# A change to a kernel

A Trainium2 kernel in raw Bass. Each change is traced through the code before it is run; then its result is given, and at the end why.

## The inputs

From the reference program:

~~~python
D_MODEL = 1024
BATCH = 1
SEQ = 2048
DEPTH = 1
GRID_W = 64
FNET_GROUPS = 4
FNET_GROUP_DIM = 128
FNET_WIDTH = FNET_GROUPS * FNET_GROUP_DIM
NA_HEADS = 8
NA_HEAD_DIM = 64
NA_WIDTH = NA_HEADS * NA_HEAD_DIM
NA_ROW_WIN = 8
NA_COL_WIN = 16
RPB_ROWS = 2 * NA_ROW_WIN - 1
RPB_COLS = 2 * NA_COL_WIN - 1
N_BRANCHES = 2
IN_WIDTH = FNET_WIDTH + 3 * NA_WIDTH + N_BRANCHES * D_MODEL
D_FF = 2816
CONV_W = 3
RMS_EPS = 1e-6
kernel_name = "fnet_natten_gated_hybrid_encoder"
_drawn_inputs = setup_inputs
def setup_inputs(seed: int = 0) -> dict:
    key = jax.random.key(seed)
    ks = jax.random.split(key, 16)
    f32 = jnp.float32
    L, D = DEPTH, D_MODEL
    nrm = lambda k, shape, scale: jax.random.normal(k, shape, f32) * scale
    return {
        "x": jax.random.normal(ks[0], (BATCH, SEQ, D), f32),
        "norm1_g": 1.0 + nrm(ks[1], (L, D), 0.05),
        "w_in": nrm(ks[2], (L, D, IN_WIDTH), D ** -0.5),
        "b_gate": nrm(ks[3], (L, N_BRANCHES, D), 0.1),
        "rpb": nrm(ks[4], (L, NA_HEADS, RPB_ROWS, RPB_COLS), 0.5),
        "w_fa": nrm(ks[5], (L, FNET_WIDTH, D), FNET_WIDTH ** -0.5),
        "w_nb": nrm(ks[6], (L, NA_WIDTH, D), NA_WIDTH ** -0.5),
        "w_out": nrm(ks[7], (L, D, D), D ** -0.5),
        "norm2_g": 1.0 + nrm(ks[8], (L, D), 0.05),
        "w_up": nrm(ks[9], (L, D, 2 * D_FF), D ** -0.5),
        "conv_w": nrm(ks[10], (L, CONV_W, 2 * D_FF), CONV_W ** -0.5),
        "conv_b": nrm(ks[11], (L, 2 * D_FF), 0.02),
        "w_down": nrm(ks[12], (L, D_FF, D), D_FF ** -0.5),
        "final_g": 1.0 + nrm(ks[13], (D,), 0.05),
    }
def setup_inputs(seed=0):
    import zlib
    import numpy as np
    out = dict(_drawn_inputs(seed))
    spreads = {}
    factors = {'b_gate': 3.641, 'conv_b': 4.155}
    for name, (base, spread) in spreads.items():
        noise = np.random.default_rng([zlib.crc32(name.encode()), seed]).standard_normal(out[name].shape)
        drawn = base * np.exp(spread * noise) if base else spread * noise
        out[name] = __import__('jax').numpy.asarray(drawn.astype(out[name].dtype))
    for name, factor in factors.items():
        out[name] = (out[name] * factor).astype(out[name].dtype)
    return out
~~~

## The kernel

This version passes the check below. Parts that the changes do not touch are left out, as marked.

~~~python
from contextlib import ExitStack
import numpy as np
import concourse.bass as bass
from concourse import mybir
F32 = mybir.dt.float32
F32R = mybir.dt.float32r
BF16 = mybir.dt.bfloat16
ALU = mybir.AluOpType
ACT = mybir.ActivationFunctionType
AX = mybir.AxisListType
P = 128
D = 1024
SEQ = 2048
KD = D // P
NTOK = SEQ // P
BLK = 512
NBLK = SEQ // BLK
TPB = BLK // P
GRID_W = 64
FNET_GROUPS, FNET_DIM = 4, 128
FNET_W = FNET_GROUPS * FNET_DIM
HEADS, HEAD_DIM = 8, 64
NA_W = HEADS * HEAD_DIM
ROW_WIN, COL_WIN = 8, 16
D_FF = 2816
EPS = 1e-6
BANKS = 8
QR, QC = 8, 16
def f32(ap):
    return ap.bitcast(F32)
SPLIT = ((0, 0), (0, 1), (1, 0))
def at_least(engine, sem, value):
    if value > 0:
        engine.wait_ge(sem, value)
class Pool:
    def __init__(self, nc, ctx, tag):
        self.nc, self.ctx, self.tag = nc, ctx, tag
    def sb(self, name, shape, dt=F32):
        return self.ctx.enter_context(self.nc.sbuf_tensor(f"{self.tag}_{name}", shape, dt))
    def banks(self):
        return self.ctx.enter_context(self.nc.psum_tensor(f"{self.tag}_psum", [P, BANKS, BLK], F32))
    def sem(self, name):
        return self.ctx.enter_context(self.nc.semaphore(f"{self.tag}_{name}"))
    def sems(self, name, n):
        return [self.sem(f"{name}{i}") for i in range(n)]
KEPT = 4
LOW = 2 * KD * BLK + 2 * KEPT * KD * P
def kept_tokens(low):
    return low[:, 0:2 * KD * BLK].rearrange("p (a k t) -> p a k t", a=2, k=KD)
def kept_weights(low):
    return low[:, 2 * KD * BLK:LOW].rearrange("p (a s k q) -> p a s k q", a=2, s=KEPT, k=KD)
def raw_queries(raw):
    return (raw[:, i * SEQ:(i + 1) * SEQ].rearrange("p (r c) -> p r c", c=GRID_W) for i in range(2))
ROWS = SEQ // GRID_W
KR, KC = 16, 32
TI, TJ = ROWS // QR, GRID_W // QC
ROW0 = [min(max(QR * i - ROW_WIN // 2, 0), ROWS - KR) for i in range(TI)]
COL0 = [min(max(QC * j - COL_WIN // 2, 0), GRID_W - KC) for j in range(TJ)]
KIND = [0, 1, 1, 2]
KINDS = 3
NEAR_R, REL_R, REL_C = 31, 46, 64
PAD_R, PAD_C = 8, 16
# ... lines 63 to 69 stand in the diff
ROW_PIECES = (
    ((0, 3, 0, KR, BASE_R[0] - (QR - 1)), (3, QR, ROW_WIN, KR, BASE_R[0] - (QR - 1)), (3, QR, 0, ROW_WIN, NEAR_R)),
    ((0, QR, 0, KR, BASE_R[1] - (QR - 1)),),
    ((3, QR, 0, KR, BASE_R[2] - (QR - 1)), (0, 3, 0, ROW_WIN, BASE_R[2] - (QR - 1)), (0, 3, ROW_WIN, KR, NEAR_R - ROW_WIN)),
)
NEG = -1.0e30
def input_phase(nc, const_in, step, steps, low, raw, x, w_in, norm_g, b_gate, eye, rpb, mask, u_out, qT_out, v_out, kT_out, gT_out, gate_w,
                padded, shifted):
    RAW, STAGES, XS = 2, 4, 2
    with ExitStack() as ctx:
        m = Pool(nc, ctx, "in")
        hA = m.sb("hA", [P, 2, KD, SEQ - BLK], F32R)
        w = m.sb("w", [P, 2, 2, KD, P], F32R)
        hB, keep = kept_tokens(low), kept_weights(low)
        wraw = raw[:, 0:RAW * D].rearrange("p (i k q) -> p i k q", i=RAW, k=KD)
        stage = raw[:, RAW * D:RAW * D + STAGES * BLK].rearrange("p (i t) -> p i t", i=STAGES)
        xt = m.sb("xt", [P, XS, D])
        square = m.sb("square", [P, D], BF16)
        ident = m.sb("ident", [P, P])
        gain = m.sb("gain", [P, D])
        gbias = m.sb("gbias", [P, 2 * KD])
        sumsq = m.sb("sumsq", [P, NTOK])
        mean = m.sb("mean", [P, NTOK])
        root = m.sb("root", [P, NTOK])
        rstd = m.sb("rstd", [P, NTOK])
        corr = m.sb("corr", [P, NTOK])
        scale = m.sb("scale", [P, NTOK])
        ps = m.banks()
        x_in = m.sems("x_in", XS)
        sumsq_done = m.sem("sumsq_done")
        mean_done = m.sem("mean_done")
        root_done = m.sem("root_done")
        x_scaled = m.sem("x_scaled")
        x_turned = m.sem("x_turned")
        head_done = m.sem("head_done")
        tail_done = m.sem("tail_done")
        w_in_raw = m.sems("w_in_raw", RAW)
        w_head = m.sem("w_head")
        w_tail = m.sem("w_tail")
        mm_done = m.sem("mm_done")
        evac_done = m.sem("evac_done")
        stored = m.sems("stored", STAGES)
        gate_stored = m.sem("gate_stored")
        padded_in = m.sem("padded_in")
        UQVK = 16
        NG = 16
        src_tile = [0, 1, 2, 3, 4, 5, 6, 7, 12, 13, 14, 15, 8, 9, 10, 11]
        slot = [0, 1, 2, 3, 4, 5, 4, 5, 0, 1, 2, 3, 4, 5, 4, 5]
        GB = NBLK - 1
        NS = NG - KEPT
        slot += [4 + t % 2 for t in range(NS)] + [t for t in range(KEPT)]
        free_at = [0, 0, 0, 0, 0, 0, 20, 24, 16, 16, 16, 16, 28, 32, 52, 56, 60, 64]
        GATES = 16 + 16 + 16 + 16
        free_at += [GATES + GB * (t - 1) for t in range(2, NS)] + [48] * KEPT
        def half(part, t):
            return w[:, part, slot[t] - KEPT] if slot[t] >= KEPT else keep[:, part, slot[t]]
        def hT(part, k, t0, width):
            if t0 >= SEQ - BLK:
                return hB[:, part, k, t0 - (SEQ - BLK):t0 - (SEQ - BLK) + width]
            return hA[:, part, k, t0:t0 + width]
        def rows(part, ks, t):
            if t * P >= SEQ - BLK:
                return hB[:, part, ks, t * P - (SEQ - BLK):(t + 1) * P - (SEQ - BLK)]
            return hA[:, part, ks, t * P:(t + 1) * P]
        def bank(n):
            return 4 + n % 4 if n < NTOK else n % BANKS
        block = ctx.enter_context(nc.Block())
        @block.sync
        def _(sp):
            def load_w(t):
                if t >= RAW:
                    sp.wait_ge(w_tail, t - RAW + 1)
                sp.dma_start(wraw[:, t % RAW], w_in[src_tile[t]]).then_inc(w_in_raw[t % RAW], 16)
            def store(n, dst):
                sp.wait_ge(evac_done, n + 1)
                sp.dma_start(dst, stage[:, n % STAGES]).then_inc(stored[n % STAGES], 16)
            def store_u(n):
                sp.wait_ge(evac_done, n + 1)
                sp.dma_start(u_out[:, :, n].rearrange("h b c -> b h c"),
                             stage[:, n % STAGES].rearrange("p (h c) -> p h c", h=FNET_GROUPS)
# ... lines 150 to 198 left out
            def insert(full_c, full_r):
                c, nc_ = (0, RPB_C) if full_c else (COL_WIN - 1 - COL_WIN // 2, COL_WIN)
# ... lines 201 to 295 left out
        def _(act):
# ... lines 297 to 328 left out
            for _ in range(16):
                act.wait_ge(mm_done, n + 1)
                act.wait_ge(stored[n % STAGES], 16 * (n // STAGES))
                nc.scalar.activation(stage[:, n % STAGES].rearrange("p (j b c) -> p j b c", b=QR, c=QC),
                                     ps[:, n % BANKS].rearrange("p (b j c) -> p j b c", b=QR, c=QC)[:, :, ::-1],
# ... lines 334 to 399 left out
def fourier_phase(nc, step, steps, low, raw, qk_in, qT, kT, u, pos_table, chan_table, fnT_out, gate_w, b_gate, gT_out):
# ... lines 401 to 407 left out
    c1, c2, c3 = (float(np.cos(np.pi * i / 8)) for i in (1, 2, 3))
# ... lines 409 to 413 left out
    with ExitStack() as ctx:
# ... lines 415 to 500 left out
        def _(dve):
# ... lines 502 to 512 left out
            def dft16(h):
# ... lines 514 to 541 left out
                mac(tmp[:, 2], mn[:, 2], c3 / c1, mn[:, 0])
                mac(tmp[:, 3], mn[:, 2], -c1 / c3, mn[:, 0])
                mac(tmp[:, 4], mn[:, 4], c2, t[:, 4])
                mac(tmp[:, 5], mn[:, 4], c2, t[:, 4], ALU.subtract)
                mac(tmp[:, 6], mn[:, 5], -c3 / c1, mn[:, 3])
                n = mac(tmp[:, 7], mn[:, 3], c3 / c1, mn[:, 5])
                after(n)
                mac(y[:, 1], tmp[:, 2], c1, tmp[:, 0])
                mac(y[:, 7], tmp[:, 2], -c1, tmp[:, 0])
                mac(y[:, 3], tmp[:, 3], c3, tmp[:, 1])
                mac(y[:, 5], tmp[:, 3], -c3, tmp[:, 1])
                mac(y[:, 9], tmp[:, 7], c1, tmp[:, 4])
                mac(y[:, 15], tmp[:, 7], c1, tmp[:, 4], ALU.subtract)
                mac(y[:, 11], tmp[:, 6], c1, tmp[:, 5])
                n = mac(y[:, 13], tmp[:, 6], c1, tmp[:, 5], ALU.subtract)
# ... lines 557 to 667 left out
                    last.then_inc(gate_mm, 1)
            def positions(g):
                pe.wait_ge(tab_tail, 2)
                pe.wait_ge(y_tail, 2 * g + 2)
                for j in range(XB):
                    n = USES * g + j
                    claim(n)
                    for d in range(2 * j, min(2 * j + 2, ND)):
                        parts = [d] if d in (0, 8) else [d, 8 + d]
                        mms = [(i, a, b) for i in parts for a, b in SPLIT]
                        for q, (i, a, b) in enumerate(mms):
                            last = nc.tensor.matmul(ps[:, n % FB, (d % 2) * 256:(d % 2) * 256 + 256],
                                                    Y[:, a, i, 0:P], tab[:, b, i],
                                                    start=(q == 0), stop=(q == len(mms) - 1))
                    last.then_inc(x_mm, 1)
            def channels(g):
                pe.wait_ge(x_tail, XB * (g + 1))
                for q, (d, w) in enumerate(DS):
                    for r in range(2):
                        n = USES * g + XB + 2 * q + r
                        claim(n)
                        for i, (a, b) in enumerate(SPLIT):
                            last = nc.tensor.matmul(ps[:, n % FB, 0:w * P], ctab[:, a, r], X[:, b, d:d + w, r],
                                                    start=(i == 0), stop=(i == 2))
                    last.then_inc(out_mm, 1)
            gates(0, 1, 2, 3, 4)
            positions(0)
            gates(5, 6)
            channels(0)
            positions(1)
            gates(7, 8, 9)
            channels(1)
            gates(10)
            positions(2)
            gates(11, 12)
            channels(2)
            gates(13)
            positions(3)
            gates(14)
            channels(3)
            gates(15)
def fourier_tables():
    A, N = SEQ // P, SEQ
    b, c = np.arange(P)[:, None], np.arange(P)[None, :]
    pos = np.zeros((P, A, 2 * P), np.float64)
    for d in range(A // 2 + 1):
        th = 2 * np.pi * ((b * (A * c + d)) % N) / N
        pos[:, d] = np.concatenate([np.cos(th), -np.sin(th)], 1)
        if 0 < d < 8:
            sign = 1.0 if d == 6 else -1.0
            pos[:, 8 + d] = sign * np.concatenate([np.sin(th), np.cos(th)], 1)
    th = 2 * np.pi * ((b * c) % FNET_DIM) / FNET_DIM
    chan = np.stack([np.cos(th), np.sin(th)], 1)
    return pos.astype(np.float32), chan.astype(np.float32)
def window_mask():
    return np.full((P, 2 * HEADS * REL_R * REL_C // P), NEG, np.float32)
def attention_phase(nc, const_in, low, raw, qk_in, qT, kT, v, shifted, eye, atT_out):
    KT = KR * KC // P
    VG = ROWS // 4
    TILES = TI * TJ
    N = HEADS * TILES
    NB = KINDS * KINDS
    PARTS = 4
    SB, PTB, OB, TB = (0, 1, 2), (3, 4), (5, 6), 7
    with ExitStack() as ctx:
        m = Pool(nc, ctx, "at")
        qraw, kraw = raw_queries(raw)
        size = 2 * SEQ
        qs, kh, kl = (low[:, i * size:(i + 1) * size].rearrange("p (h r c) -> p h r c", h=2, c=GRID_W)
                      for i in range(3))
        vs = m.sb("vs", [P, 2, VG * TJ, HEAD_DIM])
        bias = m.sb("bias", [P, 2, NB, KR * KC])
        neg = m.sb("neg", [P, 3, KR * KC])
        prob = m.sb("prob", [P, 3, KR * KC])
        pT = m.sb("pT", [P, 3, KT, P])
        o = m.sb("o", [P, 2, TILES, 2 * HEAD_DIM])
        atT = m.sb("atT", [P, ROWS, GRID_W])
        ident = m.sb("ident", [P, P])
        negmax = m.sb("negmax", [P, N])
        total = m.sb("total", [P, N])
# ... lines 748 to 753 stand in the diff
        turned, evac, stored = m.sem("turned"), m.sem("evac"), m.sem("stored")
        def whole(h):
            return h + 2
        def where(n):
            h, t = divmod(n, TILES)
            return h, t, t // TJ, t % TJ
        def turn_at(n):
            pair, t = divmod(n, 2 * TILES)
            if pair and t in (3, 5, 7, 9):
                return pair - 1, (t - 3) // 2
            return None
        block = ctx.enter_context(nc.Block())
        @block.sync
        def _(sp):
            sp.dma_start(ident[:, :], eye).then_inc(const_in, 16)
            def load_bias(h, i):
                for j in range(KINDS):
                    rows = shifted[j, h]
                    for r0, r1, k0, k1, base in ROW_PIECES[i]:
# ... lines 773 to 779 stand in the diff
                    rows = v[h]
                    src = bass.AP(rows.tensor, rows.offset + COL0[j] * run, [[GRID_W * run, 4], [run, KC], [1, run]])
                    sp.dma_start(vs[:, h % 2, j * VG:(j + 1) * VG].rearrange("p g d -> p (g d)"), src
                                 ).then_inc(v_in[h % 2], 16)
            def load(h):
                if h:
                    sp.wait_ge(q_tail, whole(h - 1))
                    sp.wait_ge(k_tail, whole(h - 1))
                    for half in range(2):
                        for dst, src in ((qraw, qT), (kraw, kT)):
                            sp.dma_start(dst[half * HEAD_DIM:(half + 1) * HEAD_DIM].rearrange("p r c -> p (r c)"),
                                         src[h * HEAD_DIM:(h + 1) * HEAD_DIM, :]).then_inc(qk_in, 16)
                if h >= 2:
                    sp.wait_ge(s_red, TILES * (h - 1))
                if h == 0:
                    load_bias(0, 0)
                    load_values(0)
                    load_bias(0, 1)
                    load_bias(0, 2)
                    return
                for i in range(KINDS):
                    load_bias(h, i)
                if h >= 2:
                    sp.wait_ge(o_mm, TILES * (h - 1))
                load_values(h)
            def store(pair):
                sp.wait_ge(evac, 4 * (pair + 1))
                sp.dma_start(atT_out[pair * P:(pair + 1) * P, :], atT[:, :]).then_inc(stored, 16)
            for h in range(HEADS):
                load(h)
                if h >= 4 and h % 2 == 0:
                    store((h - 4) // 2)
            for pair in range((HEADS - 3) // 2, HEADS // 2):
                store(pair)
            sp.wait_ge(stored, 16 * (HEADS // 2))
        @block.gpsimd
        def _(pool):
            G = nc.gpsimd
            up = slice(HEAD_DIM, P)
            for rows, heads in ((slice(0, QR), 3), (slice(QR, ROWS), 2 * PARTS)):
                pool.wait_ge(qk_heads, heads)
                if heads > 3:
                    pool.wait_ge(q_tail, 1)
                G.tensor_tensor(qs[up, 0, rows], qraw[up, rows], f32(qs[up, 0, rows]), ALU.subtract).then_inc(q_tail, 1)
            pool.wait_ge(q_tail, whole(0))
            for h in range(1, HEADS):
                s = h % 2
                pool.wait_ge(qk_heads, 2 * PARTS * h + PARTS)
                if h > 1:
                    pool.wait_ge(k_tail, whole(h - 1))
                G.tensor_tensor(qs[up, s], qraw[up], f32(qs[up, s]), ALU.subtract).then_inc(q_tail, 1)
                pool.wait_ge(qk_heads, 2 * PARTS * (h + 1))
                pool.wait_ge(q_tail, whole(h))
                G.tensor_tensor(kl[:, s], kraw[:, :], f32(kh[:, s]), ALU.subtract).then_inc(k_tail, 1)
        @block.vector
        def _(dve):
            V = nc.vector
            def reduce(n):
# ... lines 838 to 844 stand in the diff
                                       in1=bias[:, h % 2, kind], scale=-1.0, scalar=3.0e38,
                                       op0=ALU.add, op1=ALU.min, accum_out=negmax[:, n:n + 1]).then_inc(s_red, 1)
            def copy(n):
                dve.wait_ge(pT_mm, n + 1)
                if n >= 3:
                    dve.wait_ge(o_mm, n - 2)
                V.tensor_copy(pT[:, n % 3], ps[:, PTB[n % 2]].rearrange("p (k q) -> p k q", k=KT)).then_inc(pT_copied, 1)
            def invert(n):
                dve.wait_ge(p_exp, n + 1)
                V.reciprocal(inverse[:, n:n + 1], total[:, n:n + 1]).then_inc(inverted, 1)
            def first_k_tail(rows, heads):
                dve.wait_ge(qk_heads, heads)
                V.tensor_tensor(kl[:, 0, rows], kraw[:, rows], f32(kh[:, 0, rows]), ALU.subtract).then_inc(k_tail, 1)
            first_k_tail(slice(0, KR), 2)
            first_k_tail(slice(KR, ROWS), 5)
            for n in range(-4, N):
                if 0 <= n + 3 < N:
                    reduce(n + 3)
                if 0 <= n + 1 < N:
                    copy(n + 1)
                    invert(n + 1)
        @block.scalar
        def _(act):
            def qk_head(h, part):
                s = h % 2
                r = slice(part % PARTS * ROWS // PARTS, (part % PARTS + 1) * ROWS // PARTS)
                if part == (0 if h else PARTS):
                    act.wait_ge(qk_in, 64 * (h + 1))
                    if h >= 2:
                        act.wait_ge(s_mm, TILES * (h - 1))
                dst = (qs, kh)[part // PARTS]
                src = (qraw, kraw)[part // PARTS]
                nc.scalar.activation(dst[:, s, r], src[:, r], ACT.Copy).then_inc(qk_heads, 1)
            def exp(n):
                act.wait_ge(s_red, n + 1)
                if n >= 3:
                    act.wait_ge(pT_mm, n - 2)
                nc.scalar.activation(prob[:, n % 3], neg[:, n % 3], ACT.Exp, scale=-1.0, bias=negmax[:, n:n + 1],
                                     accum_out=total[:, n:n + 1]).then_inc(p_exp, 1)
            def divide(n):
                h, t, _, _ = where(n)
                act.wait_ge(o_mm, n + 1)
                act.wait_ge(inverted, n + 1)
                pair = h // 2
                if pair >= 2 and h % 2 == 0 and t == 0:
                    act.wait_ge(turned, 4 * (pair - 1))
                nc.scalar.activation(o[:, pair % 2, t, (h % 2) * HEAD_DIM:(h % 2 + 1) * HEAD_DIM],
                                     ps[:, OB[n % 2], 0:HEAD_DIM], ACT.Copy,
                                     scale=inverse[:, n:n + 1]).then_inc(o_done, 1)
            def turn(pair, i):
                act.wait_ge(turned, 4 * pair + i + 1)
                if pair and i == 0:
                    act.wait_ge(stored, 16 * pair)
                nc.scalar.activation(
                    atT[:, i * QR:(i + 1) * QR].rearrange("p b (j c) -> p j b c", c=QC),
                    ps[:, TB].rearrange("p (j b c) -> p j b c", b=QR, c=QC)[:, :, ::-1], ACT.Copy).then_inc(evac, 1)
            for part in (PARTS, PARTS + 1, 0, PARTS + 2, PARTS + 3, 1, 2, 3):
                qk_head(0, part)
            for n in range(-4, N + 1):
                h, t, _, _ = where(max(n, 0))
                if n >= 1:
                    divide(n - 1)
                if 0 <= n + 3 < N:
                    exp(n + 3)
                if 0 <= n < N:
                    if n and turn_at(n - 1):
                        turn(*turn_at(n - 1))
                    if h + 1 < HEADS and t < 2 * PARTS:
                        qk_head(h + 1, t)
            for i in range(TI):
                turn(HEADS // 2 - 1, i)
        @block.tensor
        def _(pe):
            def scores(n):
                h, t, i, j = where(n)
                if n == 0:
                    pe.wait_ge(q_tail, 1)
                    pe.wait_ge(k_tail, 1)
                elif t == 0 or n == TJ:
                    pe.wait_ge(q_tail, whole(h))
# ... lines 925 to 972 left out
def mixer_output_phase(nc, const_in, step, steps, x, fnT, atT, gT, w_mix, w_out, norm_g, eye, x2_out, hT_out):
# ... lines 974 to 976 left out
    with ExitStack() as ctx:
# ... lines 978 to 1023 left out
        def loads(b, s):
# ... lines 1025 to 1027 left out
        def _(sp):
# ... lines 1029 to 1048 left out
            for b in range(NBLK):
                for s in range(KD):
# ... lines 1051 to 1056 left out
                    for _ in range(loads(b, s)):
# ... lines 1058 to 1069 left out
        def _(pool):
# ... lines 1071 to 1087 left out
            for b in range(NBLK):
                for s in range(KD):
                    w_tails(loads(b, s))
# ... lines 1091 to 1094 left out
        def _(dve):
# ... lines 1096 to 1153 left out
            for b in range(NBLK):
                for s in range(KD):
                    w_heads(b, s, loads(b, s))
# ... lines 1157 to 1253 left out
def conv_ffn_phase(nc, const_in, step, steps, x2, hT, w_up, w_down, conv, final_g, hid_d, split_d, out):
# ... lines 1255 to 1271 left out
    with ExitStack() as ctx:
# ... lines 1273 to 1301 left out
        p_mm, first_in, u_done = m.sem("p_mm"), m.sem("first_in"), m.sem("u_done")
# ... lines 1303 to 1529 left out
        def _(dve):
# ... lines 1531 to 1566 left out
            def u_two(n):
                dve.wait_ge(first_in, n + 1)
# ... lines 1569 to 1714 left out
        def _(act):
# ... lines 1716 to 1742 left out
            def first_product(n):
# ... lines 1744 to 1746 left out
                nc.scalar.activation(c[:, n % 2, VAL, 0:BLK], bank(n, X), ACT.Copy).then_inc(first_in, 1)
# ... lines 1748 to 1819 left out
        def _(pe):
            def bank_free(n, j):
                if n == 0:
                    return
                if j == Y:
                    pe.wait_ge(first_in, n)
# ... lines 1826 to 1863 left out
            def down(b, r, half):
# ... lines 1865 to 1869 left out
                for t in range(TPB):
                    if r == 0:
                        if b == 0:
                            if half == 0:
                                pe.wait_ge(first_in, PASS)
# ... lines 1875 to 1891 left out
def encoder_layer(nc, x, w_in, norm1_g, b_gate, rpb, w_mix, w_out, norm2_g, w_up, w_down, conv, final_g,
# ... lines 1893 to 1901 left out
    shifted = scratch("shifted", KINDS, HEADS, QC, REL_R, KC)
# ... lines 1903 to 1955 left out
~~~

## The check

Each version is built for the chip and then run in the instruction-level simulator with its race detector on. The run must end, and the outputs must be finite and agree with the reference within bounds. A version can fail by a data race, a semaphore race, a deadlock, NaN or inf, wrong values, a read of memory that it has not written, or a refusal by the build. The simulator fills memory that was never written with NaN and refuses most reads of bytes that still belong to an earlier tile.

## Change 1, to the kernel above

~~~diff
--- before.py
+++ after.py
@@ -63,7 +63,7 @@
 BASE_R = [ROW0[i] - QR * i + ROW_WIN - 1 + PAD_R for i in (0, 1, 3)]
 BASE_C = [COL0[j] - QC * j + COL_WIN - 1 + PAD_C for j in (0, 1, 3)]
 RPB_R, RPB_C = 2 * ROW_WIN - 1, 2 * COL_WIN - 1
-FULL_C = [(c0, c1, k) for c0, c1, k in ((0, COL_WIN // 2, 0), (0, 0, 0), (COL_WIN // 2 + 1, QC, COL_WIN))]
+FULL_C = ((0, COL_WIN // 2, 0), (0, 0, 0), (COL_WIN // 2 + 1, QC, COL_WIN))
 SHIFTS = [piece for j in range(KINDS) for c in range(QC)
           for piece in (((j, c, 0, 0, KC),) if not FULL_C[j][0] <= c < FULL_C[j][1] else
                         ((j, c, 1, FULL_C[j][2], COL_WIN), (j, c, 0, COL_WIN - FULL_C[j][2], COL_WIN)))]
@@ -748,6 +748,7 @@
         inverse = m.sb("inverse", [P, N])
         ps = m.banks()
         v_in, bias_in = m.sems("v_in", 2), [m.sems(f"bias_in{i}_", KINDS) for i in range(2)]
+        first_in = m.sem("first_in")
         qk_heads, q_tail, k_tail = (m.sem(x) for x in ("qk_heads", "q_tail", "k_tail"))
         s_mm, s_red, p_exp, pT_mm, pT_copied, o_mm, inverted, o_done = (
             m.sem(x) for x in ("s_mm", "s_red", "p_exp", "pT_mm", "pT_copied", "o_mm", "inverted", "o_done"))
@@ -773,7 +774,7 @@
                         src = bass.AP(rows.tensor, rows.offset + (base + r0 + k0) * KC,
                                       [[KC, r1 - r0], [REL_R * KC, QC], [1, (k1 - k0) * KC]])
                         sp.dma_start(bias[r0 * QC:r1 * QC, h % 2, i * KINDS + j, k0 * KC:k1 * KC], src
-                                     ).then_inc(bias_in[h % 2][i], 16)
+                                     ).then_inc(first_in if h == i == j == 0 else bias_in[h % 2][i], 16)
             def load_values(h):
                 run = VG * HEAD_DIM
                 for j in range(TJ):
@@ -838,7 +839,13 @@
                 h, t, i, j = where(n)
                 dve.wait_ge(s_mm, n + 1)
                 kind = KIND[i] * KINDS + KIND[j]
-                dve.wait_ge(bias_in[h % 2][KIND[i]], 16 * KINDS * len(ROW_PIECES[KIND[i]]) * (h // 2 + 1))
+                if n == 0:
+                    dve.wait_ge(first_in, 16 * len(ROW_PIECES[0]))
+                else:
+                    loads = KINDS * len(ROW_PIECES[KIND[i]]) * (h // 2 + 1)
+                    if h % 2 == 0 and KIND[i] == 0:
+                        loads -= len(ROW_PIECES[0])
+                    dve.wait_ge(bias_in[h % 2][KIND[i]], 16 * loads)
                 if n >= 3:
                     dve.wait_ge(p_exp, n - 2)
                 V.tensor_tensor_reduce(out=neg[:, n % 3], in0=ps[:, SB[n % 3]],
~~~

### Trace

1. The diff, hunk by hunk.
   - Hunk 1 turns `FULL_C` from a list comprehension into a literal tuple; `SHIFTS` below indexes it.
   - Hunk 2 adds semaphore `first_in` under the tag "at".
   - Hunk 3 changes the increment target of the DMAs in `load_bias` for one case, from `bias_in[0][0]` to `first_in`. The destination `bias` and source `shifted` are unchanged.
   - Hunk 4 changes the waits in `reduce(n)`: `n == 0` waits on `first_in`, and the rest wait on `bias_in` with a count adjusted for even heads and row kind 0.

2. `FULL_C`. The old comprehension was `[(c0, c1, k) for c0, c1, k in (...)]` over the same three triples: (0, 8, 0), (0, 0, 0), (9, 16, 16). The new value is those triples unaltered. `SHIFTS` uses only `FULL_C[j][0]`, `[1]`, `[2]`, which a tuple serves equally. In `insert(full_c, full_r)` the name `full_c` is a parameter, not this constant. Some users may sit in left-out lines, but only list-specific use, such as concatenation with a list, could differ, and none is printed.

3. New name `first_in`. It is made by `m.sem`, so its name is "at_first_in". The convolution phase has its own `first_in` made inside its own function through its own `m`. The attention phase's printed semaphores are 2 `v_in`, 6 `bias_in`, 3 of `qk_heads`, `q_tail`, `k_tail`, 8 of the next group and `turned`, `evac`, `stored`, plus one. The Trainium skill's overview gives the 256 on the core, of which some are reserved; about two dozen are no strain, and the name is bound before the blocks use it.

4. Which DMAs now increment `first_in`? The target is `first_in if h == i == j == 0 else bias_in[h % 2][i]`. Python chains the comparison as h == i and i == j and j == 0, so it is true only for h = 0, i = 0, j = 0; a case like h = 1, i = 1, j = 1 fails on the last term. The conditional is the whole first argument of `then_inc`, with 16 as the second. The parameter `i` of `load_bias` is a row kind, and `ROW_PIECES[0]` holds 3 pieces. Hence three DMAs, total 48, all on `first_in`. The wait is `16 * len(ROW_PIECES[0])` = 48. Could 48 be met by fewer than three completions? No other printed instruction increments it, and three increments of 16 are exactly needed, so partial engine counts cannot fill it. That matches the DMA page's rule that only the full count says the data has landed.

5. Does `reduce(0)` read only what those three wrote? n = 0 gives h = 0, t = 0, i = 0, j = 0, `kind` = 0 * 3 + 0 = 0, and it reads `bias[:, 0, 0]`. The j = 0 DMAs write `bias[..., 0, 0, ...]`. The pieces are rows 0..3 over k 0..16, rows 3..8 over k 8..16, and rows 3..8 over k 0..8. Multiplied by QC = 16 partitions and KC = 32 columns, they cover partitions 0..48 over columns 0..512, then 48..128 over 256..512, then 48..128 over 0..256. All 128 partitions by 512 columns are written. Nothing in slot 0 is left unwritten.

6. The first trips of the other branch. n = 1: h = 0, i = 0, j = 1, `KIND[1]` = 1, so `kind` = 1. `loads` = 3 * 3 * 1 = 9, less 3 because h is even and `KIND[0]` is 0, giving 6, so the wait is 96. The increments on `bias_in[0][0]` for h = 0 are j = 1 and j = 2, three pieces each: 6 DMAs, 96. So the wait demands all of them, and covers slots 1 and 2. n = 2 reads kind 1 and n = 3 reads kind 2, with the same 96. Is slot 0 read again in head 0 outside n = 0? `KIND` = [0, 1, 1, 2] has 0 only at index 0, so kind 0 occurs only at t = 0. Even if it were read again, the DVE queue has already passed the `first_in` wait.

7. Row kinds 1 and 2 in head 0. n = 4: i = 1, kind row 1, one piece, `loads` = 3, wait 48; `load_bias(0, 1)` issues three DMAs on `bias_in[0][1]`. n = 12: i = 3, kind row 2, three pieces, `loads` = 9, wait 144; nine DMAs on `bias_in[0][2]`. The subtraction is not applied to either, and no increments were moved away from them.

8. Odd and later heads. Head 1, n = 16: h % 2 = 1, no subtraction, 9 * 1 = 9, wait 144; nine DMAs for h = 1 on `bias_in[1][0]`. Head 2, n = 32: 9 * 2 - 3 = 15, wait 240; increments 6 + 9 = 15. Head 4: 27 - 3 = 24, with 6 + 9 + 9 = 24. Last even head, 6: 36 - 3 = 33, with 6 + 27 = 33. Head 7: 9 * 4 = 36, matching four odd heads. Each wait equals the total then issued, so no wait is unsatisfiable.

9. Could head 2's increments help satisfy a head 0 wait, which would be a semaphore race? Before the loads of h >= 2, SP runs `sp.wait_ge(s_red, TILES * (h - 1))`. For h = 2 that is 16, which means `reduce` of n = 0..15 has completed on DVE, and every head 0 wait on `bias_in[0]` and on `first_in` precedes those. In-flight counts never mix. The same gate closes write after read, and write after write, on slot 0: the h = 0 DMAs into `bias[:, 0, 0]` are known complete through `first_in`, then DVE's `s_red`, then SP.

10. Did the removed wait cover something else? Before, n = 0 waited for 144 on `bias_in[0][0]`, so slots 1 and 2 were complete then. Now slots 1 and 2 are guarded at n = 1, before their first read. Other operands of n = 0 are `ps[:, SB[0]]`, guarded by the kept `s_mm` wait, `neg`, whose reuse is guarded by the kept `p_exp` wait from n = 3, and `negmax[:, n:n + 1]`, a column of its own for each n. Writing slots 1 and 2 while `reduce(0)` reads slot 0 touches disjoint bytes.

11. Deadlock. SP issues `ident` and then `load(0)`, whose h = 0 path contains no wait, so all three first DMAs are issued without depending on DVE. DVE reaches `reduce(0)` at loop value -3, after `first_k_tail`, whose waits on `qk_heads` depend on ACT and on the raw loads as before. The new wait only asks for less. No cycle arises.

12. Left-out lines 925 to 972 hold the rest of the attention TensorE code. Whether they wait on `bias_in` cannot be read there; the printed reader of `bias` is DVE's `reduce` alone.

13. Weighing. No fault was met. The riskiest new access is the read of `bias[:, 0, 0]` in `reduce(0)` while six other DMAs of the same row kind are still in flight; `dve.wait_ge(first_in, 16 * len(ROW_PIECES[0]))` closes it, and the `loads -= len(ROW_PIECES[0])` line keeps the later counts exact. The forecast is a pass, with slight doubt for unseen uses of the changed names.

Verdict before the run: it passes the check (chance of passing: 96 in 100).

### Result

The version passed the check. It also gave the right result on a Trainium2 chip.

## Why change 1 passed

A near version deadlocked:

~~~text
DeadlockException: Deadlock detected!
simulate(): machine quiescent with 34 timeline(s) still parked — deadlock:
  core 0 I-5696: parked on SemWait { wait: SyncWait { sync_type: semaphore, id: 158, ant_name: Some("at_q_tail"), wait_mode: sem_ge_imm, wait_value: Some(3), wait_reg: None }, receive_overhead_ns: 0 }
  core 0 I-5911: parked on SemWait { wait: SyncWait { sync_type: semaphore, id: 157, ant_name: Some("at_qk_heads"), wait_mode: sem_ge_imm, wait_value: Some(12), wait_reg: None }, receive_overhead_ns: 35 }
[cut]
~~~

From that version to this one:

~~~diff
--- before.py
+++ after.py
@@ -775,5 +775,5 @@
                                       [[KC, r1 - r0], [REL_R * KC, QC], [1, (k1 - k0) * KC]])
                         sp.dma_start(bias[r0 * QC:r1 * QC, h % 2, i * KINDS + j, k0 * KC:k1 * KC], src
-                                     ).then_inc(bias_in[h % 2][i], 16)
+                                     ).then_inc(first_in if h == i == j == 0 else bias_in[h % 2][i], 16)
             def load_values(h):
                 run = VG * HEAD_DIM
~~~

The easiest place to break was the pairing of the new wait with its increments. `reduce(0)` waits `dve.wait_ge(first_in, 16 * len(ROW_PIECES[0]))`, which is 48. The line that meets it is `.then_inc(first_in if h == i == j == 0 else bias_in[h % 2][i], 16)`: three DMAs of 16 each, all into `bias[:, 0, 0]`. The same line takes 48 off `bias_in[0][0]`, and `loads -= len(ROW_PIECES[0])` matches that: 96 in head 0, 240 in head 2, 384 in head 4, 528 in head 6.

The near version kept `.then_inc(bias_in[h % 2][i], 16)`, so no printed line of the attention phase incremented its `first_in` and `reduce(0)` could never start. Then `s_red` stays 0, and ACT stops in `exp(0)` at `act.wait_ge(s_red, n + 1)` after the eight `qk_head(0, part)` calls. The printed wait for `at_qk_heads` at 12 is the Pool wait `2 * PARTS * h + PARTS` for head 1, with only 8 reached. The wait for `at_q_tail` at 3 is `whole(1)`, likely SP in `load(2)`. Both are downstream; the message as cut does not show the DVE wait.

The deciding rule comes from the code: a wait needs increments on its own semaphore that sum to its value.

The trace in hindsight. The forecast was right. Step 4 decided it, by finding who increments `first_in` and that three DMAs make 48; steps 6 to 8 confirmed the reduced counts for even heads. Step 3 judged semaphore space from this phase's names alone; the ids 157 and 158 in the message suggest that lower ids are taken by others, and the successful build settles the doubt. Steps 2 and 12 rested on left-out lines, for list-only uses of `FULL_C` and for other waits on `bias_in`; the pass settles both as far as this check goes. Step 9's gate, `sp.wait_ge(s_red, TILES * (h - 1))`, is what keeps head 2's increments out of head 0's counts, and it recounts to 16.

To carry over. When part of a group of DMAs moves to a new semaphore so that the first reader can start early, check that the increments really moved, that the new wait equals their sum, and that every later wait on the old semaphore drops by the same amount.
